# A change to a kernel

A Trainium2 kernel in raw Bass. Each change is traced through the code before it is run; then its result is given, and at the end why.

## The inputs

From the reference program:

~~~python
D_MODEL = 1024
BATCH = 1
SEQ = 1024
DEPTH = 1
DEC_BATCH = 8
DEC_SEQ = 1
PAST_LEN = 8192
PAGE_SIZE = 128
CONV_DIM = D_MODEL // 2
CONV_GROUPS = 8
CONV_WIDTH = 3
N_HEADS = 8
V_HEAD_DIM = (D_MODEL - CONV_DIM) // N_HEADS
QK_NOPE_DIM = 64
QK_ROPE_DIM = 32
Q_RANK = 384
KV_RANK = 256
MIX_DIM = CONV_DIM + N_HEADS * V_HEAD_DIM
IN_DIM = 3 * CONV_DIM + Q_RANK + KV_RANK + QK_ROPE_DIM
D_FF = -(-8 * D_MODEL // 768) * 256
ROPE_THETA = 10000.0
Q_BLOCK = 128
LN_EPS = 1e-5
RMS_EPS = 1e-6
ALPHA = (2 * DEPTH) ** 0.25
BETA = (8 * DEPTH) ** -0.25
SM_SCALE = (QK_NOPE_DIM + QK_ROPE_DIM) ** -0.5
NEG_INF = -1e30
kernel_name = 'hymba_conv_mla_deepnorm_adaln_step'
_drawn_inputs = setup_inputs
def setup_inputs(seed: int = 0) -> dict:
    key = jax.random.key(seed)
    ks = jax.random.split(key, 26)
    f32 = jnp.float32
    n_pages = PAST_LEN // PAGE_SIZE
    n_phys = (5 * DEC_BATCH * n_pages) // 4
    def nrm(k, shape, s):
        return jax.random.normal(k, shape, f32) * s
    page_table = jax.random.permutation(ks[5], n_phys)[:DEC_BATCH * n_pages].reshape(DEC_BATCH, n_pages).astype(jnp.int32)
    return {
        'x_prompt': nrm(ks[0], (BATCH, SEQ, D_MODEL), 1.0),
        'x_sample': nrm(ks[1], (DEC_BATCH, DEC_SEQ, D_MODEL), 1.0),
        'cache_latent': nrm(ks[2], (DEPTH, n_phys, PAGE_SIZE, KV_RANK), 1.0),
        'cache_k_rope': nrm(ks[3], (DEPTH, n_phys, PAGE_SIZE, QK_ROPE_DIM), 1.0),
        'state_conv': nrm(ks[4], (DEPTH, DEC_BATCH, CONV_WIDTH - 1, CONV_DIM), 1.0),
        'page_table': page_table,
        'c_prompt': nrm(ks[6], (BATCH, D_MODEL), 1.0),
        'c_sample': nrm(ks[7], (DEC_BATCH, D_MODEL), 1.0),
        'w_ada': nrm(ks[8], (DEPTH, D_MODEL, 6 * D_MODEL), 0.1 * D_MODEL ** -0.5),
        'b_ada': nrm(ks[9], (DEPTH, 6 * D_MODEL), 0.01),
        'w_in': nrm(ks[10], (DEPTH, D_MODEL, IN_DIM), D_MODEL ** -0.5),
        'conv_w': nrm(ks[11], (DEPTH, CONV_WIDTH, CONV_DIM), CONV_WIDTH ** -0.5),
        'g_q': 1.0 + nrm(ks[12], (DEPTH, Q_RANK), 0.02),
        'g_kv': 1.0 + nrm(ks[13], (DEPTH, KV_RANK), 0.02),
        'w_uq': nrm(ks[14], (DEPTH, Q_RANK, N_HEADS, QK_NOPE_DIM + QK_ROPE_DIM), Q_RANK ** -0.5),
        'w_uk': nrm(ks[15], (DEPTH, KV_RANK, N_HEADS, QK_NOPE_DIM), KV_RANK ** -0.5),
        'w_uv': nrm(ks[16], (DEPTH, KV_RANK, N_HEADS, V_HEAD_DIM), KV_RANK ** -0.5),
        'w_o': nrm(ks[17], (DEPTH, MIX_DIM, D_MODEL), BETA * MIX_DIM ** -0.5),
        'ln1_g': 1.0 + nrm(ks[18], (DEPTH, D_MODEL), 0.02),
        'ln1_b': nrm(ks[19], (DEPTH, D_MODEL), 0.01),
        'w_gate': nrm(ks[20], (DEPTH, D_MODEL, D_FF), D_MODEL ** -0.5),
        'w_up': nrm(ks[21], (DEPTH, D_MODEL, D_FF), D_MODEL ** -0.5),
        'w_down': nrm(ks[22], (DEPTH, D_FF, D_MODEL), BETA * D_FF ** -0.5),
        'ln2_g': 1.0 + nrm(ks[23], (DEPTH, D_MODEL), 0.02),
        'ln2_b': nrm(ks[24], (DEPTH, D_MODEL), 0.01),
    }
def setup_inputs(seed=0):
    import zlib
    import numpy as np
    out = dict(_drawn_inputs(seed))
    spreads = {}
    factors = {'cache_latent': 8.0,
     'cache_k_rope': 8.0,
     'g_q': 8.0,
     'g_kv': 2.703,
     'ln1_g': 2.79,
     'ln1_b': 5.432,
     'ln2_g': 2.904,
     'ln2_b': 5.696}
    for name, (base, spread) in spreads.items():
        noise = np.random.default_rng([zlib.crc32(name.encode()), seed]).standard_normal(out[name].shape)
        drawn = base * np.exp(spread * noise) if base else spread * noise
        out[name] = __import__('jax').numpy.asarray(drawn.astype(out[name].dtype))
    for name, factor in factors.items():
        out[name] = (out[name] * factor).astype(out[name].dtype)
    return out
~~~

## The kernel

This version passes the check below. Parts that the changes do not touch are left out, as marked.

~~~python
from contextlib import ExitStack
import concourse.bass as bass
from concourse import mybir
F32 = mybir.dt.float32
F32R = mybir.dt.float32r
I32 = mybir.dt.int32
U32 = mybir.dt.uint32
ALU = mybir.AluOpType
ACT = mybir.ActivationFunctionType
AX_X = mybir.AxisListType.X
P = 128
D = 1024
KD = D // P
SEQ = 1024
NS = 8
TT = SEQ + NS
CONV = 512
KC = CONV // P
H = 8
NOPE, ROPE, HD, VD = 64, 32, 96, 64
# ... lines 21 to 28 left out
SM = float(HD) ** -0.5
LN_EPS, RMS_EPS = 1e-5, 1e-6
CH = [(0, 384), (384, 384), (768, TT - 768)]
NEG = -1e30
class Order:
    def __init__(self, eng, sem, base=0):
        self.eng, self.sem, self.base, self.n = eng, sem, base, 0
# ... lines 36 to 50 left out
        self.ps = ctx.enter_context(nc.psum_tensor("ps", [P, 8, 512], F32))
        self.ident = self.sb("ident", [P, P])
        self.modT = self.sb("modT", [P, 6 * KD, NS + 1])
        self.attn_sT = self.sb("attn_sT", [P, KC, NS])
    def sb(self, name, shape, dt=F32):
        return self.ctx.enter_context(self.nc.sbuf_tensor(name, shape, dt))
    def sem(self, name):
        self.stage_sems.append(self.nc.alloc_semaphore(name=name))
        return self.stage_sems[-1]
# ... lines 60 to 68 left out
        def sb(name, shape, dt=F32):
            return scope.enter_context(nc.sbuf_tensor(name, shape, dt))
        sem = core.sem
        ps, ident, modT = core.ps, core.ident, core.modT
# ... lines 73 to 115 left out
        V = {n: i + 1 for i, n in enumerate(["bxT", "cT", "wukT", "uT", "mean", "cqn", "lat", "kr",
                                             "cqT", "latT", "q", "qT"])}
# ... lines 118 to 187 left out
                def turn(n):
                    pe.wait_ge(row_out, n + 1)
                    wait(pe, mod_out, n)
                    for m in range(4):
                        last = pe.transpose(ps[:, 0, m * 9:m * 9 + 9], mod_row[:, n % 2, m * P:(m + 1) * P], ident[0:9, 0:9])
                    last.then_inc(ada_turned, 1)
# ... lines 194 to 247 left out
                    order.mark(dve.tensor_scalar(S["row"][part, :], S["row"][part, :], -32 * j, None, ALU.add))
# ... lines 249 to 344 left out
def phase_decode(core, io, S):
    nc = core.nc
    with ExitStack() as scope:
        def sb(name, shape, dt=F32):
            return scope.enter_context(nc.sbuf_tensor(name, shape, dt))
        sem = core.sem
        ps, ident = core.ps, core.ident
# ... lines 352 to 362 left out
        mx = sb("mx", [64, 1])
        mrow = sb("mrow", [1, 64])
        mh = sb("mh", [1, H])
        negm = sb("negm", [64, 1])
# ... lines 367 to 369 left out
        PT, PK, PSC, PO, PM = (0, 2), 4, 5, 6, 7
        lat_in = [sem(f"lat_in{j}") for j in range(RAW)]
        kr_in = [sem(f"kr_in{j}") for j in range(RAW)]
        idx_set, kr_split, transposed, scored = sem("idx_set"), sem("kr_split"), sem("transposed"), sem("scored")
        nat_hi, nat_lo, lt_hi, lt_lo, krT_out = sem("nat_hi"), sem("nat_lo"), sem("lt_hi"), sem("lt_lo"), sem("krT_out")
        z_set, s_copied, s_added, mx_out = sem("z_set"), sem("s_copied"), sem("s_added"), sem("mx_out")
        m_turned, m_row, m_spread, negm_out = sem("m_turned"), sem("m_row"), sem("m_spread"), sem("negm_out")
        exp_out, p_turned, pT_hi, pT_lo = sem("exp_out"), sem("p_turned"), sem("pT_hi"), sem("pT_lo")
        weighed, o_out = sem("weighed"), sem("o_out")
# ... lines 379 to 442 left out
                def weigh(i, t):
                    m, c = i * 16 + t, t % NCH
                    g = (i * 16 + t - t % 8) // 8 if isinstance(i, int) else i * 2 + t // 8
                    if t % 8 == 0:
                        pe.wait_ge(pT_lo, g + 1)
                        wait(pe, o_out, g)
                    pe.wait_ge(nat_lo, m + 1)
                    for tok in range(4):
                        for hl in range(2):
                            last = pe.matmul(ps[0:16, PO, 0:KVR + 2],
                                             pT[:, (t // 8) % 2, tok, t % 8].rearrange("p a h -> p (a h)"),
                                             nat[:, hl, c, tok, :], start=t % 8 == 0 and tok == 0 and hl == 0,
                                             stop=t % 8 == 7 and tok == 3 and hl == 1)
                    last.then_inc(weighed, 1)
# ... lines 457 to 617 left out
class DecodeJoin:
    def __init__(self, core, scope, S):
        def sb(name, shape, dt=F32):
            return scope.enter_context(core.nc.sbuf_tensor(name, shape, dt))
# ... lines 622 to 628 left out
        self.rows_in, self.top_out, self.e_out, self.normed, self.turned, self.oT_out, self.valued, self.done = (
            core.lasting_sem("join_" + n) for n in ("rows_in", "top", "e", "normed", "turned", "oT", "valued", "done"))
# ... lines 631 to 636 left out
        self.den = sb("den", [NS * H, 1])
# ... lines 638 to 646 left out
    def weigh(self, dve):
        order = Order(dve, self.order)
        m_all, m_top, e_all, fin = self.m_all, self.m_top, self.e_all, self.fin
        dve.wait_ge(self.rows_in, 16 * self.fetches)
        order.mark(dve.tensor_copy(m_all[:, 0:2], self.rows[:, :, 0, KVR + 2]))
        order.then(dve.tensor_copy(m_all[:, 2:3], self.s_rows[:]))
        order.then(dve.reduce_max(m_top[:], m_all[:], AX_X))
        order.mark(dve.tensor_tensor(self.half[:], self.rows[:, :, 0, 0:KVR + 1], self.rows[:, :, 1, 0:KVR + 1], ALU.add))
        dve.tensor_scalar(m_top[:], m_top[:], -1.0, None, ALU.mult).then_inc(self.top_out, 1)
        dve.wait_ge(self.e_out, 1)
        order.mark(dve.tensor_scalar(fin[:, 0:KVR], self.lat_rows[:], e_all[:, 2:3], None, ALU.mult))
        order.then(dve.tensor_copy(fin[:, KVR:KVR + 1], e_all[:, 2:3]))
        order.then(dve.scalar_tensor_tensor(fin[:], self.half[:, 0], e_all[:, 0:1], fin[:], ALU.mult, ALU.add))
        order.then(dve.scalar_tensor_tensor(fin[:], self.half[:, 1], e_all[:, 1:2], fin[:], ALU.mult, ALU.add))
        order.then(dve.reciprocal(self.den[:], fin[:, KVR:KVR + 1]))
        dve.tensor_scalar(fin[:, 0:KVR], fin[:, 0:KVR], self.den[:], None, ALU.mult).then_inc(self.normed, 1)
    def exp(self, act):
        act.wait_ge(self.top_out, 1)
        act.activation(self.e_all[:], self.m_all[:], ACT.Exp, bias=self.m_top[:]).then_inc(self.e_out, 1)
    def turn(self, pe, bank):
        pe.wait_ge(self.normed, 1)
        for k in range(KV):
            last = pe.transpose(self.core.ps[:, bank, k * 64:(k + 1) * 64], self.fin[:, k * P:(k + 1) * P],
                                self.core.ident[0:64, 0:64])
        last.then_inc(self.turned, 1)
# ... lines 672 to 686 left out
def split_passes(left, right, k=None):
    return ((left[0], right[0]), (left[0], right[1]), (left[1], right[0]))
def phase_modulate_x(core, io, M):
    nc = core.nc
    ps, ident, modT, U = core.ps, core.ident, core.modT, M["U"]
    sem = core.sem
    with ExitStack() as scope:
        def sb(name, shape, dt=F32):
            return scope.enter_context(nc.sbuf_tensor(name, shape, dt))
# ... lines 696 to 701 left out
        turned, u_hi, u_32, u_lo, wn_hi, wn_lo = (sem(n) for n in ("xa_turned", "u_hi", "u_32", "u_lo", "wn_hi", "wn_lo"))
# ... lines 703 to 705 left out
        units = [(g, k) for g in range(4) for k in range(KD)]
        with nc.Block() as block:
# ... lines 708 to 733 left out
            def _(act):
                for n, (g, k) in enumerate(units):
                    act.wait_ge(turned, n + 1)
                    act.activation(U[:, 0, k, g * 256:(g + 1) * 256], ps[:, n % 4, 0:256], ACT.Identity,
                                   bias=modT[:, k, NS:NS + 1], scale=modT[:, KD + k, NS:NS + 1]).then_inc(u_hi, 1)
# ... lines 739 to 743 left out
            def _(dve):
# ... lines 745 to 751 left out
                for n, (g, k) in enumerate(units):
# ... lines 753 to 756 left out
                    at = U[:, :, k, g * 256:(g + 1) * 256]
# ... lines 758 to 763 left out
def phase_low_rank(core, io, M):
    nc = core.nc
    ps, ident, U = core.ps, core.ident, M["U"]
    sem = core.sem
    NT = SEQ // P
    with ExitStack() as scope:
        def sb(name, shape, dt=F32):
            return scope.enter_context(nc.sbuf_tensor(name, shape, dt))
# ... lines 772 to 784 left out
        turned, t_hi, t_lo, shifted, order_s, st_turned = (sem(n) for n in (
# ... lines 786 to 793 left out
        with nc.Block() as block:
# ... lines 795 to 811 left out
            def _(pe):
# ... lines 813 to 817 left out
                def turn(t):
                    pe.wait_ge(normed, t + 1)
                    wait(pe, t_lo, t - 1)
                    if t == 1:
                        pe.wait_ge(join.done, 2)
                    if t == 0:
                        pe.wait_ge(order_s, 2)
                    b = 4 + 2 * (t % 2)
                    for k in range(KQ):
                        pe.transpose(ps[:, b, k * P:(k + 1) * P], cn[:, t % 2, k * P:(k + 1) * P], ident[:])
                    for k in range(KV):
                        pe.transpose(ps[:, b + 1, k * P:(k + 1) * P], cn[:, t % 2, QR + k * P:QR + (k + 1) * P], ident[:])
                    pe.transpose(ps[0:ROPE, b + 1, 256:384], cn[:, t % 2, QR + KVR:], ident[:]).then_inc(turned, 1)
# ... lines 831 to 850 left out
            def _(act):
                def hi(t):
                    act.wait_ge(turned, t + 1)
                    b = 4 + 2 * (t % 2)
                    tok = slice(t * P, (t + 1) * P)
                    act.activation(cqT[:, 0, :, tok], ps[:, b, 0:QR].rearrange("p (k n) -> p k n", n=P), ACT.Copy)
                    act.activation(latT[:, 0, :, tok], ps[:, b + 1, 0:KVR].rearrange("p (k n) -> p k n", n=P), ACT.Copy).then_inc(t_hi, 1)
                join.exp(act)
                for t in range(NT):
# ... lines 860 to 862 left out
                    act.activation(sq[:], ps[:, b, 0:QR], ACT.Square, accum_out=stat[:, t % 2, 0:1]).then_inc(sq1, 1)
                    act.wait_ge(sq1, t + 1)
                    act.activation(sq[:, 0:KVR], ps[:, b + 1, 0:KVR], ACT.Square, accum_out=stat[:, t % 2, 1:2]).then_inc(squared, 1)
# ... lines 866 to 871 left out
            def _(dve):
# ... lines 873 to 876 left out
                def lo(t):
                    dve.wait_ge(t_hi, t + 1)
                    b = 4 + 2 * (t % 2)
                    tok = slice(t * P, (t + 1) * P)
                    order.mark(dve.tensor_copy(krT[ROPE * 2:ROPE * 3, 0, tok], ps[0:ROPE, b + 1, 256:384]))
                    order.mark(dve.tensor_tensor(cqT[:, 1, :, tok], ps[:, b, 0:QR].rearrange("p (k n) -> p k n", n=P),
                                                 cqT[:, 0, :, tok].bitcast(F32), ALU.subtract))
                    order.then(dve.tensor_tensor(latT[:, 1, :, tok], ps[:, b + 1, 0:KVR].rearrange("p (k n) -> p k n", n=P),
                                                 latT[:, 0, :, tok].bitcast(F32), ALU.subtract))
                    dve.tensor_tensor(krT[ROPE * 2:ROPE * 3, 1, tok], ps[0:ROPE, b + 1, 256:384],
                                      krT[ROPE * 2:ROPE * 3, 0, tok].bitcast(F32), ALU.subtract).then_inc(t_lo, 1)
                dve.wait_ge(small_in, 80)
                join.weigh(dve)
                for t in range(NT):
# ... lines 891 to 894 left out
                    dve.tensor_scalar(st[:, 3:4], st[:, 1:2], 1.0 / KVR, RMS_EPS, ALU.mult, ALU.add).then_inc(mean, 1)
                    order.mark(dve.tensor_copy(kin[:], ps[:, b + 1, KVR:KVR + ROPE]))
                    if t >= 2:
                        dve.wait_ge(turned, t - 1)
# ... lines 899 to 919 left out
                dve.wait_ge(t_lo, NT)
def phase_conv(core, io, M):
    nc = core.nc
    ps, U, Mc = core.ps, M["U"], M["Mc"]
    sem = core.sem
    HALF = KD // 2
    with ExitStack() as scope:
        def sb(name, shape, dt=F32):
            return scope.enter_context(nc.sbuf_tensor(name, shape, dt))
# ... lines 929 to 932 left out
        o32 = sb("conv_o", [P, 2, 384])
# ... lines 934 to 946 left out
        with nc.Block() as block:
# ... lines 948 to 967 left out
            def split_hi(act, j):
# ... lines 969 to 971 left out
                act.activation(whl[:, n % 2, 0, f * HALF:(f + 1) * HALF], raw[:, f], ACT.Copy).then_inc(w_hi, 1)
            def split_lo(dve, j):
                n, f = halves[j]
                dve.wait_ge(w_hi, j + 1)
                at = whl[:, n % 2, :, f * HALF:(f + 1) * HALF]
                dve.tensor_tensor(at[:, 1], raw[:, f], at[:, 0].bitcast(F32), ALU.subtract).then_inc(w_lo, 1)
            @block.scalar
            def _(act):
                split_hi(act, 0)
                split_hi(act, 1)
                for n in range(3 * KC):
# ... lines 983 to 985 left out
                    if n % 3 == 0:
                        for c, (t0, tn) in enumerate(CH):
# ... lines 988 to 990 left out
                            act.activation(hy[:, t0:t0 + tn], ps[:, u % 6, 0:tn], ACT.Copy).then_inc(read, 1)
                    if n % 3 == 2:
                        for c, (t0, tn) in enumerate(CH):
                            v = 3 * (n // 3) + c
                            act.wait_ge(gated, v + 1)
                            act.activation(Mc[:, 0, n // 3, t0:t0 + tn], o32[:, v % 2, 0:tn], ACT.Copy).then_inc(o_hi, 1)
            @block.vector
            def _(dve):
# ... lines 999 to 1002 left out
                for n in range(3 * KC):
# ... lines 1004 to 1021 left out
                    if n % 3 == 2:
                        for c, (t0, tn) in enumerate(CH):
# ... lines 1024 to 1030 left out
                            dve.tensor_tensor(Mc[:, 1, k, t0:t0 + tn], o32[:, v % 2, 0:tn],
                                              Mc[:, 0, k, t0:t0 + tn].bitcast(F32), ALU.subtract).then_inc(o_lo, 1)
                dve.wait_ge(o_lo, 3 * KC)
def phase_prompt_attention(core, io, M):
    nc = core.nc
    ps, ident = core.ps, core.ident
    sem = core.sem
    cqT, latT, krT, Ma = M["cqT"], M["latT"], M["krT"], M["Ma"]
    NT = SEQ // P
# ... lines 1040 to 1073 stand in the diff
                body(i)
        def later(i):
            return not isinstance(i, int)
        with nc.Block() as block:
            @block.sync
            def _(sp):
                sp.dma_start(trig[NOPE:P, :], io["rope_T"]).then_inc(trig_in, 16)
                def body(i):
# ... lines 1082 to 1086 left out
                    for hh in range(2):
                        for n, (dst, src) in enumerate(((slice(0, HD), slice(0, HD)), (slice(HD, HD + 16), slice(NOPE + 16, HD)),
                                         (slice(HD + 16, P), slice(NOPE, NOPE + 16)))):
                            s_ap = uq_d[:, :, bass.ds(i * 2 + hh, 1), src].rearrange("p k h d -> p k (h d)")
                            if hh == 0 and n == 0 and later(i):
                                sp.wait_ge(trig_in, 16)
                                sp.wait_ge(w_lo, done)
                            sp.dma_start(uq[:, :, hh, dst], s_ap).then_inc(w_in_s, 16)
                    sp.dma_start(uk[:], uk_d[:, :, bass.ds(i * P, P)]).then_inc(w_in_s, 16)
                    sp.dma_start(uv[:], uv_d[:, :, bass.ds(i * P, P)]).then_inc(w_in_s, 16)
                pairs(body, sp)
            @block.gpsimd
# ... lines 1099 to 1106 stand in the diff
                    act.wait_ge(w_in_s, i * 128 + 128)
                    if later(i):
                        act.wait_ge(proj, i * 8)
                    act.activation(uq2[:, 0], uq[:], ACT.Copy)
# ... lines 1111 to 1117 stand in the diff
                        act.activation(QT[0:NOPE, 0, hh, c * 512:(c + 1) * 512], ps[0:NOPE, n, :], ACT.Copy).then_inc(q_hi, 1)
                    for n in range(2):
                        act.wait_ge(proj, i * 8 + 5 + n)
                        for hh in range(2):
                            last = act.activation(KT[0:NOPE, 0, hh, n * 512:(n + 1) * 512],
                                                  ps[NOPE * hh:NOPE * hh + NOPE, 4 + n, :], ACT.Copy)
# ... lines 1124 to 1165 stand in the diff
                        hh, c = n // 2, n % 2
                        j = 0
                        for k in range(KQ):
                            for w, x in split_passes([uq2[:, hl, k, hh] for hl in range(2)],
                                                     [cqT[:, hl, k, c * 512:(c + 1) * 512] for hl in range(2)]):
                                last = pe.matmul(ps[:, n, :], w, x, start=j == 0, stop=j == 3 * KQ - 1)
                                j += 1
# ... lines 1173 to 1181 left out
                    for b in range(2):
                        for tt in range(4):
                            t = 4 * b + tt
                            j = 0
                            for k in range(KV):
                                for x, w in split_passes([latT[:, hl, k, t * P:(t + 1) * P] for hl in range(2)],
                                                         [ukv2[:, hl, 1, k] for hl in range(2)]):
# ... lines 1189 to 1233 stand in the diff
                order0 = Order(dve, sample_set)
# ... lines 1235 to 1242 stand in the diff
                    order.mark(dve.tensor_tensor(uq2[:, 1], uq[:], uq2[:, 0].bitcast(F32), ALU.subtract))
                    for n, x in enumerate((uk, uv)):
                        last = dve.tensor_tensor(ukv2[:, 1, n], x[:], ukv2[:, 0, n].bitcast(F32), ALU.subtract)
                    last.then_inc(w_lo, 1)
                    for n in range(4):
                        hh, c = n // 2, n % 2
                        tok = slice(c * 512, (c + 1) * 512)
                        dve.wait_ge(q_hi, i * 4 + n + 1)
                        order.mark(dve.tensor_tensor(QT[0:NOPE, 1, hh, tok], ps[0:NOPE, n, :], QT[0:NOPE, 0, hh, tok].bitcast(F32), ALU.subtract))
                        order.mark(dve.tensor_tensor(r1[NOPE:HD], ps[NOPE:HD, n, :], trig[NOPE:HD, tok], ALU.mult))
                        order.then(dve.tensor_tensor(r2[NOPE:HD], ps[HD:P, n, :], trig[HD:P, tok], ALU.mult))
                        order.then(dve.tensor_tensor(r1[NOPE:HD], r1[NOPE:HD], r2[NOPE:HD], ALU.add))
                        order.then(dve.tensor_copy(QT[NOPE:HD, 0, hh, tok], r1[NOPE:HD]))
                        order.then(dve.tensor_tensor(QT[NOPE:HD, 1, hh, tok], r1[NOPE:HD], QT[NOPE:HD, 0, hh, tok].bitcast(F32), ALU.subtract))
                    for n in range(2):
                        dve.wait_ge(k_hi, i * 2 + n + 1)
                        tok = slice(n * 512, (n + 1) * 512)
                        for hh in range(2):
                            order.mark(dve.tensor_tensor(KT[0:NOPE, 1, hh, tok], ps[NOPE * hh:NOPE * hh + NOPE, 4 + n, :],
# ... lines 1262 to 1314 stand in the diff
                order0.then(dve.tensor_copy(Ma[:, 0, :, SEQ:], core.attn_sT[:]))
                order0.then(dve.tensor_tensor(Ma[:, 1, :, SEQ:], core.attn_sT[:], Ma[:, 0, :, SEQ:].bitcast(F32), ALU.subtract))
TILES = [(t, P) for t in range(SEQ // P)] + [(SEQ // P, NS)]
CHT = [[0, 1, 2], [3, 4, 5], [6, 7, 8]]
class Norm:
    def __init__(self, core, sb, name, x_rows, g, b, banks):
# ... lines 1321 to 1329 left out
        self.gb_in, self.x_in, self.turned, self.rest = s("gb_in"), [s("x_in0"), s("x_in1")], s("turned"), s("rest")
        self.summed, self.var, self.root_out, self.normed = s("summed"), s("var"), s("root"), s("normed")
        self.scaled, self.done, self.order = s("scaled"), s("done"), s("order")
# ... lines 1333 to 1340 left out
    def turn(self, pe, t, zT):
        rows = TILES[t][1]
        wait(pe, self.summed, t - 1)
        for m in range(KD):
            last = pe.transpose(self.core.ps[0:rows, self.banks[t % 2] + m // 4, (m % 4) * P:(m % 4 + 1) * P],
                                zT(m), self.core.ident[:])
        last.then_inc(self.turned, 1)
    def stats(self, dve, t, freed=None):
# ... lines 1349 to 1351 left out
        dve.wait_ge(self.turned, t + 1)
# ... lines 1353 to 1355 left out
        dve.scalar_tensor_tensor(y, self.x[0:rows, s], ALPHA,
                                 self.core.ps[0:rows, b:b + 2, :].rearrange("p b n -> p (b n)"),
                                 ALU.mult, ALU.add).then_inc(self.summed, 1)
# ... lines 1359 to 1365 left out
        dve.tensor_scalar(mv[:, 2:3], mv[:, 1:2], LN_EPS, None, ALU.add).then_inc(self.var, 1)
# ... lines 1367 to 1370 left out
    def scale(self, dve, t):
        rows, s = TILES[t][1], t % 2
        y, mv = self.y[0:rows, s], self.mv[0:rows, s]
        dve.wait_ge(self.root_out, t + 1)
        dve.reciprocal(mv[:, 3:4], mv[:, 3:4]).then_inc(self.recip, 1)
        dve.wait_ge(self.recip, t + 1)
        dve.tensor_scalar(y, y, mv[:, 0:1], mv[:, 3:4], ALU.subtract, ALU.mult).then_inc(self.normed, 1)
    def affine(self, pool, t):
# ... lines 1379 to 1383 left out
        pool.tensor_tensor(y, y, self.g[0:rows], ALU.mult).then_inc(self.scaled, 1)
        pool.wait_ge(self.scaled, t + 1)
        pool.tensor_tensor(y, y, self.b[0:rows], ALU.add).then_inc(self.done, 1)
def phase_output_projection(core, io, M):
    nc = core.nc
    ps, ident, modT = core.ps, core.ident, core.modT
    sem = core.sem
    X = M["X"]
    with ExitStack() as scope:
        def sb(name, shape, dt=F32):
            return scope.enter_context(nc.sbuf_tensor(name, shape, dt))
# ... lines 1395 to 1404 left out
        w_hi, w_lo, summed, gated, y_used = (sem("wo_" + n) for n in ("hi", "lo", "summed", "gated", "y_used"))
        back, u_hi, u_32, u_lo = (sem("u2_" + n) for n in ("back", "hi", "32", "lo"))
# ... lines 1407 to 1417 left out
        with nc.Block() as block:
# ... lines 1419 to 1481 left out
            def _(act):
                def step(c, what, t):
# ... lines 1484 to 1486 left out
                    elif rows == P:
                        for h in range(2):
                            act.wait_ge(back, 2 * t + h + 1)
                            act.wait_ge(summed, 8 * (c + 1))
                            for j in range(4):
                                k = 4 * h + j
                                act.activation(X(0, k)[:, t * P:(t + 1) * P], ps[:, 7, j * P:(j + 1) * P], ACT.Identity,
                                               bias=modT[:, 3 * KD + k, NS:NS + 1],
                                               scale=modT[:, 4 * KD + k, NS:NS + 1]).then_inc(u_hi, 1)
# ... lines 1496 to 1498 left out
                for c in range(3):
                    for m in range(KD):
                        n = 8 * c + m
                        if c < 2:
                            act.wait_ge(summed, n + 1)
                            act.activation(yT[:, c % 2, m, :], ps[:, n % 3, 0:384], ACT.Copy,
                                           scale=modT[:, 2 * KD + m, NS:NS + 1]).then_inc(gated, 1)
# ... lines 1506 to 1568 left out
def phase_ffn(core, io, M):
    nc = core.nc
    ps, ident, modT = core.ps, core.ident, core.modT
    sem = core.sem
    X = M["X"]
    NF = FF // P
    with ExitStack() as outer:
        acc = outer.enter_context(nc.sbuf_tensor("acc", [P, KD, TT], F32))
        with ExitStack() as scope:
            def sb(name, shape, dt=F32):
                return scope.enter_context(nc.sbuf_tensor(name, shape, dt))
# ... lines 1580 to 1599 left out
            with nc.Block() as block:
# ... lines 1601 to 1680 left out
                def _(dve):
# ... lines 1682 to 1685 left out
                    def body(i, first, last):
# ... lines 1687 to 1703 left out
                        for c, (t0, tn) in enumerate(CH):
                            for m in range(KD):
                                q = 8 * c + m
                                dve.wait_ge(down, i * 24 + q + 1)
                                at = acc[:, m, t0:t0 + tn]
# ... lines 1709 to 1775 left out
            def sb(name, shape, dt=F32):
                return decode_scope.enter_context(nc.sbuf_tensor(name, shape, dt))
# ... lines 1778 to 1787 left out
def prompt(core, io, new_token):
    nc = core.nc
    io["x1_scratch"] = nc.dram_tensor("x1_scratch", [TT, D], F32, kind="Internal").ap()
    Mc, Ma = core.sb("mix_conv", [P, 2, KC, TT], F32R), core.sb("mix_attn", [P, 2, KC, TT], F32R)
    c_flat, a_flat = (m[:].rearrange("p a k t -> p (a k t)") for m in (Mc, Ma))
    M = dict(Mc=Mc, Ma=Ma, Xh=(Mc, Ma), X=lambda hl, k: (Mc, Ma)[k // KC][:, hl, k % KC, :],
# ... lines 1794 to 1796 left out
    with ExitStack() as scope:
        def sb(name, shape, dt=F32):
            return scope.enter_context(nc.sbuf_tensor(name, shape, dt))
        M["cqT"], M["latT"] = sb("cqT_hl", [P, 2, KQ, SEQ], F32R), sb("latT_hl", [P, 2, KV, SEQ], F32R)
        with ExitStack() as inner:
            M["U"] = inner.enter_context(nc.sbuf_tensor("U", [P, 2, KD, TT], F32R))
            M["stateT"] = inner.enter_context(nc.sbuf_tensor("stateT", [P, KC, NS, 2], F32))
            M["convT"] = inner.enter_context(nc.sbuf_tensor("convT", [P, KC, 3], F32))
# ... lines 1805 to 1819 left out
    inv = (1.0 / (np.float32(10000.0) ** (np.arange(0, ROPE, 2, dtype=np.float32) / np.float32(ROPE)))).astype(np.float32)
# ... lines 1821 to 1848 left out
~~~

## The check

Each version is built for the chip and then run in the instruction-level simulator with its race detector on. The run must end, and the outputs must be finite and agree with the reference within bounds. A version can fail by a data race, a semaphore race, a deadlock, NaN or inf, wrong values, a read of memory that it has not written, or a refusal by the build. The simulator fills memory that was never written with NaN and refuses most reads of bytes that still belong to an earlier tile.

## Change 1, to the kernel above

~~~diff
--- before.py
+++ after.py
@@ -1040,34 +1040,45 @@
     with ExitStack() as scope:
         def sb(name, shape, dt=F32):
             return scope.enter_context(nc.sbuf_tensor(name, shape, dt))
-        QT = sb("QT", [HD, 2, 2, SEQ], F32R)
-        KT = sb("KT", [HD, 2, 2, SEQ], F32R)
-        V = sb("V", [P, 2, NT, 2 * VD], F32R)
-        prob = sb("prob", [P, 2, SEQ])
-        PT = sb("PT", [P, 2, 2, SEQ], F32R)
+        QT = sb("QT", [HD + 1, 2, 2, SEQ], F32R)
+        KT = sb("KT", [HD + 1, 2, 2, SEQ], F32R)
+        V = sb("V", [P, 2, NT, 2, VD + 1], F32R)
+        prob = sb("prob", [P, 2, 512])
+        PT = sb("PT", [P, 4, 2, 512], F32R)
         uq = sb("uq_raw", [P, KQ, 2, P])
         uk = sb("uk_raw", [P, KV, P])
         uv = sb("uv_raw", [P, KV, P])
         uq2 = sb("uq_hl", [P, 2, KQ, 2, P], F32R)
         ukv2 = sb("ukv_hl", [P, 2, 2, KV, P], F32R)
         trig = sb("trig", [P, SEQ])
-        mask = sb("mask", [P, P])
+        mask = sb("mask", [P, 2, P])
+        mask_r = sb("mask_r", [P, 2, P], F32R)
+        ident_r = sb("ident_r", [P, P], F32R)
         r1 = sb("rot1", [HD, 512])
         r2 = sb("rot2", [HD, 512])
-        mx = sb("pmx", [P, 2])
-        negm = sb("pnegm", [P, 2])
-        den = sb("pden", [P, 2])
-        rden = sb("prden", [P, 2])
+        top = sb("top", [P, 2 * NT])
+        o_raw = sb("o_raw", [VD + 1, 2, 512])
+        rden = sb("prden", [1, 2, 512])
+        o32 = sb("o32", [P, 2, 512])
+        ones = sb("ones_pa", [1, VD])
         w_in_s, trig_in, mask_ok = sem("pa_w_in"), sem("pa_trig_in"), sem("pa_mask")
         w_hi, w_lo, proj = sem("pa_w_hi"), sem("pa_w_lo"), sem("pa_proj")
-        q_hi, q_lo, rot, k_hi, k_lo, v_hi, v_lo = (sem("pa_" + n) for n in ("q_hi", "q_lo", "rot", "k_hi", "k_lo", "v_hi", "v_lo"))
-        scored, negm_out, exp_out, inv_out, scaled = (sem("pa_" + n) for n in ("scored", "negm", "exp", "inv", "scaled"))
-        turned, pt_hi, pt_lo, weighed, a_hi, a_lo = (sem("pa_" + n) for n in ("turned", "pt_hi", "pt_lo", "weighed", "a_hi", "a_lo"))
-        order_s, kr_set, sample_set = sem("pa_order"), sem("pa_kr"), sem("pa_sample")
-        proj_read, masked, max_out = sem("pa_proj_read"), sem("pa_masked"), sem("pa_max")
+        q_hi, k_hi, v_hi = (sem("pa_" + n) for n in ("q_hi", "k_hi", "v_hi"))
+        top_ps, top_out, row_ps, row_set = (sem("pa_" + n) for n in ("top_ps", "top_out", "row_ps", "row_set"))
+        scored, exp_out, pt_hi, pt_lo, weighed = (sem("pa_" + n) for n in ("scored", "exp", "pt_hi", "pt_lo", "weighed"))
+        o_out, inv_out, inv_ps, o_scaled, a_hi, a_lo = (sem("pa_" + n) for n in ("o_out", "inv", "inv_ps", "o_scaled", "a_hi", "a_lo"))
+        order_s, sample_set, const_set = sem("pa_order"), sem("pa_sample"), sem("pa_const")
+        proj_read = sem("pa_proj_read")
         flat = ps[:, :, :].rearrange("p b n -> p (b n)")
         units = [(hh, qb) for hh in range(2) for qb in range(NT)]
-        NU = len(units)
+        groups = [(hh, c) for hh in range(2) for c in range(2)]
+        blocks = [(G, kb, max(0, kb - 4 * c) * P) for G, (hh, c) in enumerate(groups) for kb in range(4 * c + 4)]
+        NU, NB, NGR = len(units), len(blocks), len(groups)
+        LAST = [n for n in range(NB) if n + 1 == NB or blocks[n + 1][0] != blocks[n][0]]
+        UNITS_AT = {0: (4, 5), 1: (6, 7), 4: (8,), 5: (9,), 6: (10,), 7: (11,), 8: (12,), 9: (13,), 10: (14,), 11: (15,)}
+        ROW_AT = {3: 1, 10: 2, 14: 3}
+        OUT_AT = {n + 4: G for G, n in enumerate(LAST)}
+        STEPS = NB + 9
         def pairs(body, eng):
             body(0)
             with eng.Fori(1, H // 2) as i:
@@ -1099,8 +1110,10 @@
             def _(pool):
                 pool.memset(mask[:], 0.0).then_inc(mask_ok, 1)
                 pool.wait_ge(mask_ok, 1)
-                pool.affine_select(out=mask[:], in_=mask[:], compare_op=ALU.is_ge, fill=NEG, base=0,
+                pool.affine_select(out=mask[:, 0], in_=mask[:, 0], compare_op=ALU.is_ge, fill=NEG, base=0,
                                    pattern=[[-1, P]], channel_multiplier=1).then_inc(mask_ok, 1)
+                pool.affine_select(out=mask[:, 1], in_=mask[:, 1], compare_op=ALU.is_ge, fill=NEG, base=0,
+                                   pattern=[[1, P]], channel_multiplier=-1).then_inc(mask_ok, 1)
             @block.scalar
             def _(act):
                 def body(i):
@@ -1111,7 +1124,7 @@
                     act.activation(ukv2[:, 0, 0], uk[:], ACT.Copy)
                     act.activation(ukv2[:, 0, 1], uv[:], ACT.Copy).then_inc(w_hi, 1)
                     if later(i):
-                        act.wait_ge(weighed, i * NU)
+                        act.wait_ge(weighed, i * NB)
                     for n in range(4):
                         hh, c = n // 2, n % 2
                         act.wait_ge(proj, i * 8 + n + 1)
@@ -1124,42 +1137,54 @@
                         last.then_inc(k_hi, 1)
                     for n in range(2):
                         act.wait_ge(proj, i * 8 + 7 + n)
-                        act.activation(V[:, 0, 4 * n:4 * n + 4, :].rearrange("p t d -> p (t d)"), ps[:, 6 + n, :], ACT.Copy)\
+                        act.activation(V[:, 0, 4 * n:4 * n + 4, :, 0:VD], ps[:, 6 + n, :].rearrange("p (t h d) -> p t h d", t=4, h=2), ACT.Copy)\
                            .then_inc(v_hi, 1)
-                    def exp(u):
-                        hh, qb = units[u]
-                        act.wait_ge(negm_out, i * NU + u + 1)
-                        if u >= 2 or later(i):
-                            act.wait_ge(turned, i * NU + u - 1)
-                        n = (qb + 1) * P
-                        act.activation(prob[:, u % 2, 0:n], flat[:, 1024 * (u % 2):1024 * (u % 2) + n], ACT.Exp,
-                                       bias=negm[:, u % 2:u % 2 + 1], scale=SM, accum_out=den[:, u % 2:u % 2 + 1]).then_inc(exp_out, 1)
-                    def hi(u):
-                        hh, qb = units[u]
-                        act.wait_ge(turned, i * NU + u + 1)
-                        if u >= 2 or later(i):
-                            act.wait_ge(weighed, i * NU + u - 1)
-                        n = (qb + 1) * P
-                        act.activation(PT[:, u % 2, 0, 0:n], flat[:, 2048:2048 + n], ACT.Copy).then_inc(pt_hi, 1)
-                    def out_hi(b):
-                        hh, q0 = b // 2, (b % 2) * 512
-                        act.wait_ge(weighed, i * NU + 4 * b + 4)
-                        act.activation(Ma[VD * hh:VD * hh + VD, 0, bass.ds(i, 1), q0:q0 + 512].rearrange("p a n -> p (a n)"),
-                                       ps[0:VD, 6 + b % 2, :], ACT.Copy).then_inc(a_hi, 1)
-                    exp(0)
-                    exp(1)
-                    for u in range(NU):
-                        hi(u)
-                        if u + 2 < NU:
-                            exp(u + 2)
-                        if u % 4 == 0 and u:
-                            out_hi(u // 4 - 1)
-                    out_hi(3)
+                    def exp(n):
+                        q0 = blocks[n][2]
+                        act.wait_ge(scored, i * NB + n + 1)
+                        if n >= 2 or later(i):
+                            act.wait_ge(pt_lo, i * NB + n - 1)
+                        act.activation(prob[:, n % 2, q0:], ps[:, 4 + n % 2, q0:], ACT.Exp, scale=SM).then_inc(exp_out, 1)
+                    def hi(n):
+                        q0 = blocks[n][2]
+                        act.wait_ge(exp_out, i * NB + n + 1)
+                        if n >= 4 or later(i):
+                            act.wait_ge(weighed, i * NB + n - 3)
+                        act.activation(PT[:, n % 4, 0, q0:], prob[:, n % 2, q0:], ACT.Copy).then_inc(pt_hi, 1)
+                    def row(G):
+                        hh, c = groups[G]
+                        act.wait_ge(row_ps, i * NGR + G + 1)
+                        act.activation(QT[HD:HD + 1, 0, hh, c * 512:(c + 1) * 512], ps[0:1, 7, :], ACT.Copy, scale=-1.0)\
+                           .then_inc(row_set, 1)
+                    def out(G):
+                        act.wait_ge(weighed, i * NB + LAST[G] + 1)
+                        if G >= 2 or later(i):
+                            act.wait_ge(o_scaled, i * NGR + G - 1)
+                        act.activation(o_raw[:, G % 2], ps[0:VD + 1, 6, :], ACT.Copy).then_inc(o_out, 1)
+                    def out_hi(G):
+                        hh, c = groups[G]
+                        act.wait_ge(o_scaled, i * NGR + G + 1)
+                        act.activation(Ma[VD * hh:VD * hh + VD, 0, bass.ds(i, 1), c * 512:(c + 1) * 512].rearrange("p a n -> p (a n)"),
+                                       o32[VD * hh:VD * hh + VD, G % 2], ACT.Copy).then_inc(a_hi, 1)
+                    row(0)
+                    for n in range(STEPS):
+                        if n < NB:
+                            exp(n)
+                        if 1 <= n <= NB:
+                            hi(n - 1)
+                        if n in ROW_AT:
+                            row(ROW_AT[n])
+                        if n in OUT_AT:
+                            out(OUT_AT[n])
+                        if n - 4 in OUT_AT:
+                            out_hi(OUT_AT[n - 4])
                 pairs(body, act)
             @block.tensor
             def _(pe):
                 def body(i):
                     pe.wait_ge(w_lo, i + 1)
+                    if not later(i):
+                        pe.wait_ge(const_set, 8)
                     if later(i):
                         pe.wait_ge(a_lo, i * 4)
                     for n in range(4):
@@ -1189,45 +1214,73 @@
                                     last = pe.matmul(ps[:, 6 + b, tt * P:(tt + 1) * P], x, w, start=j == 0, stop=j == 3 * KV - 1)
                                     j += 1
                         last.then_inc(proj, 1)
-                    def score(u):
+                    def unit(u):
                         hh, qb = units[u]
-                        if u >= 2:
-                            pe.wait_ge(exp_out, i * NU + u - 1)
+                        if u >= 2 or later(i):
+                            pe.wait_ge(top_out, i * NU + u - 1)
                         for c in range((qb + 4) // 4):
                             n = min(512, (qb + 1) * P - c * 512)
-                            for j, (q, k) in enumerate(split_passes([QT[:, hl, hh, qb * P:(qb + 1) * P] for hl in range(2)],
-                                                                    [KT[:, hl, hh, c * 512:c * 512 + n] for hl in range(2)])):
-                                last = pe.matmul(ps[:, 2 * (u % 2) + c, 0:n], q, k, start=j == 0, stop=j == 2)
+                            diagonal = c == qb // 4
+                            last = pe.matmul(ps[:, 2 * (u % 2) + c, 0:n], QT[0:HD, 0, hh, qb * P:(qb + 1) * P],
+                                             KT[0:HD, 0, hh, c * 512:c * 512 + n], start=True, stop=not diagonal)
+                            if diagonal:
+                                last = pe.matmul(ps[:, 2 * (u % 2) + c, n - P:n], ident_r[:], mask_r[:, 0], start=False, stop=True)
+                        last.then_inc(top_ps, 1)
+                    def row(G):
+                        pe.wait_ge(top_out, i * NU + 4 * G + 4)
+                        if G in (1, 3):
+                            pe.wait_ge(row_set, i * NGR + G)
+                        if G == 2:
+                            pe.wait_ge(o_scaled, i * NGR + 1)
+                        for j in range(4):
+                            last = pe.matmul(ps[0:1, 7, j * P:(j + 1) * P], top[:, 4 * G + j:4 * G + j + 1], ident[:],
+                                             start=True, stop=True)
+                        last.then_inc(row_ps, 1)
+                    def score(n):
+                        G, kb, q0 = blocks[n]
+                        hh, c = groups[G]
+                        pe.wait_ge(row_set, i * NGR + G + 1)
+                        if n >= 2 or later(i):
+                            pe.wait_ge(exp_out, i * NB + n - 1)
+                        diagonal = kb >= 4 * c
+                        for j, (k, q) in enumerate(split_passes([KT[:, hl, hh, kb * P:(kb + 1) * P] for hl in range(2)],
+                                                                [QT[:, hl, hh, c * 512 + q0:(c + 1) * 512] for hl in range(2)])):
+                            last = pe.matmul(ps[:, 4 + n % 2, q0:], k, q, start=j == 0, stop=j == 2 and not diagonal)
+                        if diagonal:
+                            last = pe.matmul(ps[:, 4 + n % 2, q0:q0 + P], ident_r[:], mask_r[:, 1], start=False, stop=True)
                         last.then_inc(scored, 1)
-                    def turn(u):
-                        hh, qb = units[u]
-                        pe.wait_ge(scaled, i * NU + u + 1)
-                        if u:
-                            pe.wait_ge(pt_lo, i * NU + u)
-                        for kb in range(qb + 1):
-                            last = pe.transpose(flat[:, 2048 + kb * P:2048 + (kb + 1) * P], prob[:, u % 2, kb * P:(kb + 1) * P], ident[:])
-                        last.then_inc(turned, 1)
-                    def weigh(u):
-                        hh, qb = units[u]
-                        pe.wait_ge(pt_lo, i * NU + u + 1)
-                        if u >= 8 and u % 4 == 0:
-                            pe.wait_ge(a_lo, i * 4 + u // 4 - 1)
-                        j = 0
-                        for kb in range(qb + 1):
-                            for v, p in split_passes([V[:, hl, kb, hh * VD:(hh + 1) * VD] for hl in range(2)],
-                                                     [PT[:, u % 2, hl, kb * P:(kb + 1) * P] for hl in range(2)]):
-                                last = pe.matmul(ps[0:VD, 6 + (u // 4) % 2, (u % 4) * P:(u % 4 + 1) * P], v, p,
-                                                 start=j == 0, stop=j == 3 * (qb + 1) - 1)
-                                j += 1
+                    def weigh(n):
+                        G, kb, q0 = blocks[n]
+                        hh, c = groups[G]
+                        pe.wait_ge(pt_lo, i * NB + n + 1)
+                        if kb == 0 and (G or later(i)):
+                            pe.wait_ge(o_out, i * NGR + G)
+                        for j, (v, p) in enumerate(split_passes([V[:, hl, kb, hh, :] for hl in range(2)],
+                                                                [PT[:, n % 4, hl, q0:] for hl in range(2)])):
+                            last = pe.matmul(ps[0:VD + 1, 6, q0:], v, p, start=kb == 0 and j == 0, stop=n in LAST and j == 2)
                         last.then_inc(weighed, 1)
+                    def spread(G):
+                        pe.wait_ge(inv_out, i * NGR + G + 1)
+                        if G < 2:
+                            pe.wait_ge(row_set, i * NGR + (2, 4)[G])
+                        else:
+                            pe.wait_ge(o_scaled, i * NGR + G)
+                        pe.matmul(ps[0:VD, 7, :], ones[:], rden[:, G % 2], start=True, stop=True).then_inc(inv_ps, 1)
                     pe.wait_ge(proj_read, i * 2 + 2)
-                    score(0)
-                    score(1)
-                    for u in range(NU):
-                        turn(u)
-                        if u + 2 < NU:
-                            score(u + 2)
-                        weigh(u)
+                    for u in range(4):
+                        unit(u)
+                    row(0)
+                    for n in range(STEPS):
+                        if n < NB:
+                            score(n)
+                        for u in UNITS_AT.get(n, ()):
+                            unit(u)
+                        if n in ROW_AT:
+                            row(ROW_AT[n])
+                        if n - 2 in OUT_AT:
+                            spread(OUT_AT[n - 2])
+                        if 3 <= n < NB + 3:
+                            weigh(n - 3)
                 pairs(body, pe)
             @block.vector
             def _(dve):
@@ -1235,8 +1288,15 @@
                 for hh in range(2):
                     order0.mark(dve.tensor_copy(KT[NOPE:HD, :, hh, :], krT[NOPE:HD].bitcast(F32)))
                 order0.wait()
+                for hl in range(2):
+                    dve.memset(KT[HD:HD + 1, hl].bitcast(F32), 1.0 - hl).then_inc(const_set, 1)
+                    dve.memset(V[:, hl, :, :, VD:].bitcast(F32), 1.0 - hl).then_inc(const_set, 1)
+                dve.memset(QT[HD:HD + 1, 1].bitcast(F32), 0.0).then_inc(const_set, 1)
+                dve.memset(ones[:], 1.0).then_inc(const_set, 1)
+                dve.tensor_copy(ident_r[:], ident[:]).then_inc(const_set, 1)
+                dve.wait_ge(mask_ok, 3)
+                dve.tensor_copy(mask_r[:], mask[:]).then_inc(const_set, 1)
                 dve.wait_ge(trig_in, 16)
-                dve.wait_ge(mask_ok, 2)
                 def body(i):
                     order = Order(dve, order_s, i * 29)
                     dve.wait_ge(w_hi, i + 1)
@@ -1262,53 +1322,47 @@
                                                          KT[0:NOPE, 0, hh, tok].bitcast(F32), ALU.subtract))
                     for n in range(2):
                         dve.wait_ge(v_hi, i * 2 + n + 1)
-                        dve.tensor_tensor(V[:, 1, 4 * n:4 * n + 4, :].rearrange("p t d -> p (t d)"), ps[:, 6 + n, :],
-                                          V[:, 0, 4 * n:4 * n + 4, :].rearrange("p t d -> p (t d)").bitcast(F32),
+                        dve.tensor_tensor(V[:, 1, 4 * n:4 * n + 4, :, 0:VD], ps[:, 6 + n, :].rearrange("p (t h d) -> p t h d", t=4, h=2),
+                                          V[:, 0, 4 * n:4 * n + 4, :, 0:VD].bitcast(F32),
                                           ALU.subtract).then_inc(proj_read, 1)
-                    def top(u):
+                    def unit(u):
                         hh, qb = units[u]
-                        n = (qb + 1) * P
-                        base = 1024 * (u % 2)
-                        dve.wait_ge(scored, i * NU + u + 1)
-                        if u >= 2 or later(i):
-                            dve.wait_ge(exp_out, i * NU + u - 1)
-                        diag = flat[:, base + qb * P:base + n]
-                        dve.tensor_tensor(diag, diag, mask[:], ALU.add).then_inc(masked, 1)
-                        dve.wait_ge(masked, i * NU + u + 1)
-                        dve.reduce_max(mx[:, u % 2:u % 2 + 1], flat[:, base:base + n], AX_X).then_inc(max_out, 1)
-                        dve.wait_ge(max_out, i * NU + u + 1)
-                        dve.tensor_scalar(negm[:, u % 2:u % 2 + 1], mx[:, u % 2:u % 2 + 1], -SM, None, ALU.mult).then_inc(negm_out, 1)
-                    def inverse(u):
-                        hh, qb = units[u]
-                        n = (qb + 1) * P
-                        dve.wait_ge(exp_out, i * NU + u + 1)
-                        dve.reciprocal(rden[:, u % 2:u % 2 + 1], den[:, u % 2:u % 2 + 1]).then_inc(inv_out, 1)
-                        dve.wait_ge(inv_out, i * NU + u + 1)
-                        dve.tensor_scalar(prob[:, u % 2, 0:n], prob[:, u % 2, 0:n], rden[:, u % 2:u % 2 + 1], None, ALU.mult).then_inc(scaled, 1)
-                    def lo(u):
-                        hh, qb = units[u]
-                        n = (qb + 1) * P
-                        dve.wait_ge(pt_hi, i * NU + u + 1)
-                        dve.tensor_tensor(PT[:, u % 2, 1, 0:n], flat[:, 2048:2048 + n], PT[:, u % 2, 0, 0:n].bitcast(F32),
+                        dve.wait_ge(top_ps, i * NU + u + 1)
+                        dve.reduce_max(top[:, u:u + 1], flat[:, 1024 * (u % 2):1024 * (u % 2) + (qb + 1) * P], AX_X).then_inc(top_out, 1)
+                    def lo(n):
+                        q0 = blocks[n][2]
+                        dve.wait_ge(pt_hi, i * NB + n + 1)
+                        dve.tensor_tensor(PT[:, n % 4, 1, q0:], prob[:, n % 2, q0:], PT[:, n % 4, 0, q0:].bitcast(F32),
                                           ALU.subtract).then_inc(pt_lo, 1)
-                    def out_lo(b):
-                        hh, q0 = b // 2, (b % 2) * 512
-                        dve.wait_ge(a_hi, i * 4 + b + 1)
-                        at = Ma[VD * hh:VD * hh + VD, :, bass.ds(i, 1), q0:q0 + 512]
-                        dve.tensor_tensor(at[:, 1].rearrange("p a n -> p (a n)"), ps[0:VD, 6 + b % 2, :],
+                    def inverse(G):
+                        dve.wait_ge(o_out, i * NGR + G + 1)
+                        dve.reciprocal(rden[:, G % 2], o_raw[VD:VD + 1, G % 2]).then_inc(inv_out, 1)
+                    def scale(G):
+                        hh = groups[G][0]
+                        dve.wait_ge(inv_ps, i * NGR + G + 1)
+                        if G >= 2 or later(i):
+                            dve.wait_ge(a_lo, i * NGR + G - 1)
+                        dve.tensor_tensor(o32[VD * hh:VD * hh + VD, G % 2], ps[0:VD, 7, :], o_raw[0:VD, G % 2], ALU.mult)\
+                           .then_inc(o_scaled, 1)
+                    def out_lo(G):
+                        hh, c = groups[G]
+                        dve.wait_ge(a_hi, i * NGR + G + 1)
+                        at = Ma[VD * hh:VD * hh + VD, :, bass.ds(i, 1), c * 512:(c + 1) * 512]
+                        dve.tensor_tensor(at[:, 1].rearrange("p a n -> p (a n)"), o32[VD * hh:VD * hh + VD, G % 2],
                                           at[:, 0].rearrange("p a n -> p (a n)").bitcast(F32), ALU.subtract).then_inc(a_lo, 1)
-                    top(0)
-                    top(1)
-                    inverse(0)
-                    for u in range(NU):
-                        lo(u)
-                        if u + 1 < NU:
-                            inverse(u + 1)
-                        if u + 2 < NU:
-                            top(u + 2)
-                        if u % 4 == 0 and u:
-                            out_lo(u // 4 - 1)
-                    out_lo(3)
+                    for u in range(4):
+                        unit(u)
+                    for n in range(STEPS):
+                        for u in UNITS_AT.get(n, ()):
+                            unit(u)
+                        if 1 <= n <= NB:
+                            lo(n - 1)
+                        if n - 1 in OUT_AT:
+                            inverse(OUT_AT[n - 1])
+                        if n - 3 in OUT_AT:
+                            scale(OUT_AT[n - 3])
+                        if n - 4 in OUT_AT:
+                            out_lo(OUT_AT[n - 4])
                     assert order.n == 29
                 pairs(body, dve)
                 dve.wait_ge(a_lo, 16)
~~~

### Trace

**Step 1. The hunks in order.**
- Buffers: `QT` and `KT` gain partition 96. `V` becomes `[P,2,NT,2,65]`, `prob` shrinks to `[P,2,512]`, `PT` has four slots. New: `mask_r`, `ident_r`, `top`, `o_raw`, `rden` as a row, `o32`, `ones`. Semaphores are replaced, and schedule tables are added.
- gpsimd: two `affine_select`s, `mask_ok` reaches 3.
- scalar: wait `weighed, i * NB`; `V` written as `0:VD`; `exp`, `hi`, `row`, `out`, `out_hi`.
- tensor: wait `const_set, 8`; `unit` on banks 0-3, `row` and `spread` on bank 7, `score` on banks 4-5, `weigh` on bank 6.
- vector: constants, then `unit`, `lo`, `inverse`, `scale`, `out_lo`.

**Step 2. The tables by hand.** Groups are (0,0), (0,1), (1,0), (1,1) with 4, 8, 4 and 8 blocks, so NB=24 and LAST=[3,11,15,23]. OUT_AT={7:0, 15:1, 19:2, 27:3} and STEPS=33. Units 4G..4G+3 are the query blocks of group G. `ROW_AT` sets rows 1, 2, 3 at steps 3, 10, 14; their groups start scoring at n=4, 12, 16. The last `out_lo` is at step 31, inside 33. Every unit 4..15 appears once in `UNITS_AT`.

**Step 3. Constants.** Are the new bytes written before PE reads them? DVE increments `const_set` four times in the `hl` loop, then for `QT` row 96 low, `ones`, `ident_r` and `mask_r`: 8. PE waits for 8. `mask_r` follows `mask_ok` 3, which is memset plus two selects. `unit` reads `QT[0:HD]`, so the unset high row 96 is not touched; `score` reads it only after `row_set, i * NGR + G + 1`. The `V` memset covers column 64 and the ACT and DVE writes cover `0:VD`, disjoint bytes. The float32r tensors get memsets through `bitcast(F32)` with 1.0 and 0.0, values that need no rounding; whether the build asks for a float32r producer here, the Trainium skill does not say.

**Step 4. Arithmetic of the scores.** High-low passes at row 96 give 1·(-top), then 1·0, then 0·(-top), so the score is q·k - top. `top` is the maximum of the high-only product, slightly off the true maximum, and -top is rounded on write. Both errors are one constant per query and cancel, since the denominator comes from the same probabilities: column 64 of `V` is 1 high, 0 low, giving the sum of both halves. Exp cannot overflow from a small overshoot.

Masks: `mask[:, 0]` keeps q-k >= 0 with queries on partitions and lands on columns n-P:n, which is the diagonal block. `mask[:, 1]` keeps q-k >= 0 with keys on partitions and lands at q0. The identity as stationary passes it unchanged. The masked terms become exp(-1e29)=0.

**Step 5. Accumulation flags.** Could a later start wipe a partial sum? In bank 6 the only start of `weigh` is kb=0, j=0, where q0=0 for every group, so all 512 columns are set before narrower blocks add. In `score` the start covers q0 onward and the mask adds inside it. The final stop covers only part of the columns; the Trainium skill's PSUM page says last_mm has no effect. In `row` four starts hit disjoint columns of bank 7; clearing bits leaves the earlier data, and nothing accumulates afterwards.

**Step 6. First steps, engine by engine.** PE issues units 0..3 (unit 2 needs `top_out` 1), row(0) needs 4, which DVE provides from its four units. ACT row(0) sets `row_set` 1 and score(0) goes. Step 1: score(1), units 6 and 7 need `top_out` 5 and 6, given by DVE step 0 and then step 1. ACT exp(1), hi(0); DVE lo(0). exp(2) needs `pt_lo` 1, available. Step 3: row(1) needs `top_out` 8, already issued on DVE before lo(0). Step 4: score(4) needs `row_set` 2 from ACT step 3, whose exp(3) needs `pt_lo` 2 from DVE step 2. No cycle.

**Step 7. Middle trips.** Step 7: PE score(7), then weigh(4) waits `o_out` 1; ACT exp(7), hi(6), out(0) with `weighed` 4 from PE step 6. DVE inverse(0) at 8, spread(0) at 9, scale(0) at 10. At step 10 PE row(2) waits `o_scaled` 1. DVE reaches scale(0) after unit(14), which PE issued before row(2), and after lo(9), whose hi(9) ACT issues before its own row(2). This was the likeliest deadlock and it resolves. At 17 spread(1) waits `row_set` 4, from step 14. At 21 and 29 `o_scaled` 2 and 3 come from steps 18 and 22.

**Step 8. Slot reuse.** `prob` n%2: exp(n) waits `pt_lo` n-1, so lo(n-2) is done. `PT` n%4: hi(n) waits `weighed` n-3, so weigh(n-4) is done, and lo(n) follows `pt_hi`. `o_raw` G%2: `o_scaled` G-1. `rden` G%2: inverse(G) follows out(G), which followed scale(G-2), which followed spread(G-2). `o32` G%2: `a_lo` G-1, itself behind `a_hi`. Each holds with the loop offset too.

**Step 9. Bank sharing.** Banks 0-3: unit u waits `top_out` u-1, the reader of u-2. Banks 4-5: score(n) waits exp(n-2). Bank 6: `o_out`. Bank 7: row(1) waits `row_set` 1, spread(0) `row_set` 2, row(2) `o_scaled` 1, row(3) `row_set` 3, spread(1) `row_set` 4. Across trips PE waits `a_lo, i * 4`, behind which all last readers lie, among them unit(15), scale(3), out(3), exp(23). ACT overwrites `QT` after `weighed` i*24, which follows every score.

**Step 10. Operand rules.** `scale` has one PSUM and one SBUF input; `lo` has both SBUF inputs at partition 0; `out_lo` has both at 64·hh. The reciprocal moves from partition 64 to 0, ScalarE from 0 to 96. Matmul widths are at most 512. A stationary of 65 columns gives 65 output partitions, within 128; the skill states no evenness rule for it. The 4-D `V` views merge to two free dims (130 = 2·65). `assert order.n == 29`: 24 + 1 + 4 still holds.

**Step 11. Space.** Phase buffers: 61568 for QT, KT, V, prob, PT; 19456 for weights and `trig`; 6656 for masks, identity and rotation; 12608 for top, o_raw, rden, o32, ones: 100288 bytes. Lasting: Mc and Ma 66048, cqT and latT 40960, core with `lat_s`, `s_new` and `conv_kept` 3584. Sum 210880 against about 212,800. `krT` would add 8192 if it had storage of its own, and then it would not fit; its definition is among the left-out lines. The presence of `a_flat` views beside it, and its absence from the line that allocates `cqT`, suggest an alias into Ma. Then is that alias safe? It is read only by the copies ahead of `order0.wait()`, before any Ma write. Growth is 10656 bytes. Space stays an open risk, not a finding.

**Step 12. Weighing.** No race, cycle or wrong index was found. The riskiest new access is bank 7, shared by `row` and `spread`; `pe.wait_ge(o_scaled, i * NGR + 1)` and `(2, 4)[G]` close it. What remains is a build refusal over space or a float32r operand. The forecast is a pass.

Verdict before the run: it passes the check (chance of passing: 77 in 100).

### Result

The version passed the check.

## Why change 1 passed

A near version deadlocked:

~~~text
DeadlockException: Deadlock detected!
simulate(): machine quiescent with 17 timeline(s) still parked — deadlock:
  core 0 I-11951: parked on SemWait { wait: SyncWait { sync_type: semaphore, id: 116, ant_name: Some("pa_w_lo"), wait_mode: sem_ge_reg, wait_value: None, wait_reg: Some("SP_SP_pairs_fori_5770_i_snap_5773") }, receive_overhead_ns: 0 }
  core 0 I-5872: parked on SemWait { wait: SyncWait { sync_type: semaphore, id: 125, ant_name: Some("pa_scored"), wait_mode: sem_ge_imm, wait_value: Some(5), wait_reg: None }, receive_overhead_ns: 4 }
[cut]
~~~

From that version to this one:

~~~diff
--- before.py
+++ after.py
@@ -1173,11 +1173,10 @@
                         if 1 <= n <= NB:
                             hi(n - 1)
-                        if n - 1 in ROW_AT:
-                            row(ROW_AT[n - 1])
+                        if n in ROW_AT:
+                            row(ROW_AT[n])
                         if n in OUT_AT:
                             out(OUT_AT[n])
                         if n - 4 in OUT_AT:
                             out_hi(OUT_AT[n - 4])
-                    assert STEPS > LAST[-1] + 8
                 pairs(body, act)
             @block.tensor
~~~

A tight place is the start of group 1, block 4. PE's `score(4)` runs `pe.wait_ge(row_set, i * NGR + G + 1)`, so it needs `row_set` at 2. ACT gives that in `row(1)`. ACT's `exp(4)` waits for `scored` at 5, which only `score(4)` gives. ACT must therefore issue `row(1)` before `exp(4)`. `ROW_AT = {3: 1, ...}` with ACT's `if n in ROW_AT: row(ROW_AT[n])` puts it at step 3, one step ahead.

PE issues its own `row(1)` at step 3 too, after `score(3)`, and the `top_out` 8 it needs comes from DVE's step 1. Nothing in that chain needs `exp(4)`.

The near version used `n - 1 in ROW_AT` on ACT, which moved `row(1)` to step 4, behind `exp(4)`. The message shows I-5872 parked on `pa_scored`, `wait_value: Some(5)`. That is the first trip's `exp(4)`. PE's `score(4)` then likely waits for `row_set` 2; that entry is not in the printed part. I-11951 on `pa_w_lo` is likely a consequence: SP waits for weights that DVE has not yet split.

Rows 2 and 3 would have moved to steps 11 and 15, still before blocks 12 and 16, so only row 1 closed a cycle. The removed assert is inert: 33 > 23 + 8. The wait rule and PE's half of the cycle come from the code; the message shows ACT's half, the park at `exp(4)`.

On a chip. No chip run of this version is shown, and a pass in the simulator leaves that open.

The trace in hindsight. The forecast was right. Step 6 decided it: it followed "score(4) needs `row_set` 2 from ACT step 3" and found no cycle, without spelling out that `exp(4)` would sit behind it.

Step 6 has one false detail: `top_out` 5 and 6 "given by DVE step 0 and then step 1". `UNITS_AT[0]` is (4, 5), so both come from DVE step 0.

Step 7 called `row(2)` waiting for `o_scaled` 1 "the likeliest deadlock". The near run shows another tight place, `row(1)` against `exp(4)`.

The pass settles, for build and simulator, the space doubt of step 11, where the alias of `krT` was a guess about left-out lines, and the float32r memsets of step 3.

To carry over. When a software-pipelined schedule places a producer step by a table, check on each engine that it is issued before that engine's own first wait which, through another engine, depends on it; a shift by one step can close the cycle.
